# A change to a kernel

A Trainium2 kernel in raw Bass. Each change is traced through the code before it is run; then its result is given, and at the end why.

## The inputs

From the reference program:

~~~python
D_MODEL = 1024
BATCH = 1
SEQ = 512
DEPTH = 2
N_A_LAYERS = DEPTH // 2
N_B_LAYERS = DEPTH - N_A_LAYERS
S5_GROUP = 16
S5_GROUPS = D_MODEL // S5_GROUP
S5_STATE = 64
DT_MIN = 1e-3
DT_MAX = 1e-1
LAMBDA_RE_MAX = -1e-4
HEAD_DIM = 64
N_Q_HEADS = D_MODEL // HEAD_DIM
N_KV_HEADS = 4
Q_PER_KV = N_Q_HEADS // N_KV_HEADS
WINDOW = 128
BLOCK = 128
D_FF = 4 * D_MODEL
NORM_EPS = 1e-5
kernel_name = "yoco_s5_swa_sink_hybrid"
_drawn_inputs = setup_inputs
def setup_inputs(seed: int = 0) -> dict:
    key = jax.random.key(seed)
    ks = jax.random.split(key, 26)
    f32 = jnp.float32
    nrm = lambda k, shape, s: jax.random.normal(k, shape, f32) * s
    G, P, GC, D = S5_GROUPS, S5_STATE, S5_GROUP, D_MODEL
    HQ = N_Q_HEADS * HEAD_DIM
    HKV = N_KV_HEADS * HEAD_DIM
    x = jax.random.normal(ks[0], (BATCH, SEQ, D), f32)
    norm_mix = 1.0 + nrm(ks[1], (DEPTH, D), 0.02)
    norm_mlp = 1.0 + nrm(ks[2], (DEPTH, D), 0.02)
    norm_kv = 1.0 + nrm(ks[3], (D,), 0.02)
    norm_final = 1.0 + nrm(ks[4], (D,), 0.02)
    s5_a_re = -0.5 + nrm(ks[5], (N_A_LAYERS, G, P), 0.01)
    s5_a_im = (jnp.pi * jnp.arange(P, dtype=f32))[None, None, :] + nrm(ks[6], (N_A_LAYERS, G, P), 0.01)
    s5_log_dt = jax.random.uniform(ks[7], (N_A_LAYERS, G), f32, math.log(DT_MIN), math.log(DT_MAX))
    s5_b_re = nrm(ks[8], (N_A_LAYERS, G, P, GC), (2.0 * GC) ** -0.5)
    s5_b_im = nrm(ks[9], (N_A_LAYERS, G, P, GC), (2.0 * GC) ** -0.5)
    s5_c_re = nrm(ks[10], (N_A_LAYERS, G, GC, P), P ** -0.5)
    s5_c_im = nrm(ks[11], (N_A_LAYERS, G, GC, P), P ** -0.5)
    s5_d = nrm(ks[12], (N_A_LAYERS, D), 1.0)
    s5_w_glu = nrm(ks[13], (N_A_LAYERS, D, 2 * D), D ** -0.5)
    s5_b_glu = nrm(ks[14], (N_A_LAYERS, 2 * D), 0.01)
    w_kv = nrm(ks[15], (D, 2 * HKV), D ** -0.5)
    b_kv = nrm(ks[16], (2 * HKV,), 0.01)
    w_q = nrm(ks[17], (N_B_LAYERS, D, HQ), D ** -0.5)
    b_q = nrm(ks[18], (N_B_LAYERS, HQ), 0.01)
    sinks = nrm(ks[19], (N_B_LAYERS, N_Q_HEADS), 0.5)
    w_o = nrm(ks[20], (N_B_LAYERS, HQ, D), HQ ** -0.5)
    b_o = nrm(ks[21], (N_B_LAYERS, D), 0.01)
    w_mlp_in = nrm(ks[22], (DEPTH, D, D_FF), D ** -0.5)
    w_mlp_out = nrm(ks[23], (DEPTH, D_FF, D), D_FF ** -0.5)
    return {"x": x, "norm_mix": norm_mix, "norm_mlp": norm_mlp, "norm_kv": norm_kv,
            "norm_final": norm_final, "s5_a_re": s5_a_re, "s5_a_im": s5_a_im,
            "s5_log_dt": s5_log_dt, "s5_b_re": s5_b_re, "s5_b_im": s5_b_im,
            "s5_c_re": s5_c_re, "s5_c_im": s5_c_im, "s5_d": s5_d, "s5_w_glu": s5_w_glu,
            "s5_b_glu": s5_b_glu, "w_kv": w_kv, "b_kv": b_kv, "w_q": w_q, "b_q": b_q,
            "sinks": sinks, "w_o": w_o, "b_o": b_o, "w_mlp_in": w_mlp_in,
            "w_mlp_out": w_mlp_out}
def setup_inputs(seed=0):
    import zlib
    import numpy as np
    out = dict(_drawn_inputs(seed))
    spreads = {}
    factors = {'norm_mix': 6.371,
     'norm_kv': 8.0,
     'norm_final': 8.074,
     's5_a_re': 64.0,
     's5_b_glu': 8.0,
     'b_kv': 46.775,
     'b_q': 8.0,
     'sinks': 64.0,
     'b_o': 46.278}
    for name, (base, spread) in spreads.items():
        noise = np.random.default_rng([zlib.crc32(name.encode()), seed]).standard_normal(out[name].shape)
        drawn = base * np.exp(spread * noise) if base else spread * noise
        out[name] = __import__('jax').numpy.asarray(drawn.astype(out[name].dtype))
    for name, factor in factors.items():
        out[name] = (out[name] * factor).astype(out[name].dtype)
    return out
~~~

## The kernel

This version passes the check below. Parts that the changes do not touch are left out, as marked.

~~~python
from contextlib import ExitStack
import numpy as np
import concourse.bass as bass
from concourse import mybir
F32 = mybir.dt.float32
F32R = mybir.dt.float32r
ALU = mybir.AluOpType
ACT = mybir.ActivationFunctionType
AX = mybir.AxisListType
P = 128
D = 1024
L = 512
KT = D // P
FF = 4 * D
NB_FF = FF // D
EPS = 1e-5
J = 8
NK = L // J
C = 16
G = D // C
S = 64
GP = G // 2
OCT = 8
NO = G // OCT
OGP = OCT // 2
HD = 64
NQ = 16
NKV = 4
BLK = 128
NBLK = L // BLK
QUADS = 4
LAM_MAX = -1e-4
U_GLU = 0
U_MLP = (U_GLU + 2 * KT, U_GLU + 2 * KT + 2 * NB_FF * KT + 4 + 2 * KT)
U_KV = U_MLP[0] + 2 * NB_FF * KT
U_Q = U_KV + 4
U_O = U_Q + KT
NU = U_MLP[1] + 2 * NB_FF * KT
assert U_O + KT == U_MLP[1] and U_GLU == 0
PRM = {}
_at = 0
# ... lines 42 to 45 left out
N_PRM = _at
N_LAM = PRM["log_dt"][1]
NPOW = (J + 1) + J
CST = {}
# ... lines 50 to 53 left out
N_CST = _at
COL = {}
# ... lines 56 to 60 left out
N_COL = _at
H_MLP = (KT, KT + NB_FF * KT + KT)
H_O = KT + NB_FF * KT
SETUP_EXP, SETUP_PH, SETUP_POW, SETUP_MS = 4, 10, 25, 46
STAT_A = (1, 3, 4, 5)
TWO_PI = 6.283185
PI_ = 3.1415925
ROUND = 1.5 * 2.0 ** 23
def build(nc, panels, xu_d, x_d, prm_d, ddiag_d, cst_d, mask_d, col_d, out_d):
    ctx = ExitStack()
    with ctx:
        def sb(name, shape, dt=F32, where=ctx):
            return where.enter_context(nc.sbuf_tensor(name, shape, dt))
        def sem(name):
            return ctx.enter_context(nc.semaphore(name))
# ... lines 76 to 88 left out
        stat = sb("stat", [P, L])
        scol = sb("scol", [P, NBLK])
        gate_sb = sb("gate_sb", [P, 2])
        t1 = sb("t1", [P, L])
        t2 = sb("t2", [P, 2, L])
        s5 = ExitStack()
        prm = sb("prm", [P, N_PRM], where=s5)
        ddiag = sb("ddiag", [C, 2, GP, C], where=s5)
        small = sb("small", [P, 16, GP], where=s5)
        ph = sb("ph", [P, GP, NPOW], where=s5)
        mag = sb("mag", [P, GP, NPOW], where=s5)
        rnd = sb("rnd", [P, GP, NPOW], where=s5)
        l_im = sb("l_im", [P, GP, NPOW], where=s5)
        l_re = sb("l_re", [P, GP, NPOW], where=s5)
        nl_re = sb("nl_re", [P, GP, J + 1], where=s5)
        nl_im = sb("nl_im", [P, GP, J + 1], where=s5)
        x_re = sb("x_re", [P, GP, J], where=s5)
        x_im = sb("x_im", [P, GP, J], where=s5)
        cosk = sb("cosk", [P, GP, NK], where=s5)
        sink_ = sb("sink_", [P, GP, NK], where=s5)
        phk = t1.rearrange("p (g k) -> p g k", k=NK)
        phr = rstd.rearrange("p (g k) -> p g k", k=NK)
        rstd_u = sb("rstd_u", [P, 2, NK], where=s5)
        p_ri = sb("p_ri", [P, 2, 2, OGP, J, C], where=s5)
        u_sb = sb("u_sb", [P, 2, OCT, NK], where=s5)
        w_k = sb("w_k", [P, 2, OGP, J + 1, C], where=s5)
        w_ri = sb("w_ri", [P, 2, 2, OGP, J + 1, C], where=s5)
        v_ri = sb("v_ri", [P, 2, 2, OGP, P], where=s5)
        k_out = sb("k_out", [C, 2, OGP, P], where=s5)
        p_0 = sb("p_0", [P, 2, OGP, 2, 32], where=s5)
        toep = sb("toep", [P, 2, 2, OGP, P], where=s5)
        decay = sb("decay", [P, 2, 2, OGP, NK], where=s5)
        rc = sb("rc", [P, 2, OGP, NK], where=s5)
        rs = sb("rs", [P, 2, OGP, NK], where=s5)
        rb = sb("rb", [P, 2, OGP, NK], where=s5)
        st = sb("st", [P, 2, 2, OGP, NK + 1], where=s5)
        y_sb = sb("y_sb", [P, 2, OCT * NK], where=s5)
        xy = sb("xy", [P, G, NK], where=s5)
        s5.close()
        hid = sb("hid", [P, 2, 2, KT, L], F32R)
        over = ExitStack()
        act = sb("act", [P, 2, KT, L], F32R, where=over)
        over.close()
        over = ExitStack()
        qT = sb("qT", [P, KT, L], where=over)
        qstage = sb("qstage", [P, 2, 4, BLK], where=over)
        pT = sb("pT", [P, 2, 4, 2, BLK], where=over)
        o_sb = sb("o_sb", [P, 2, 4, HD], where=over)
        fill = sb("fill", [P, 32 * 256 - (KT * L + 2 * 4 * BLK + 2 * 4 * 2 * BLK + 2 * 4 * HD)], where=over)
        kT = sb("kT", [P, 2, BLK + L], where=over)
        v_sb = sb("v_sb", [P, 1 + NBLK, NKV * HD], where=over)
        s_sb = sb("s_sb", [P, 2, 4, 2 * BLK], where=over)
        mask = sb("mask", [P, NBLK, 2 * BLK], where=over)
        mx = sb("mx", [P, 2, 4], where=over)
        negm = sb("negm", [P, 2, 4], where=over)
        sm = sb("sm", [P, 2, 4], where=over)
        es = sb("es", [P, 2, 4], where=over)
        den = sb("den", [P, 2, 4], where=over)
        rden = sb("rden", [P, 2, 4], where=over)
        over.close()
        ps = ctx.enter_context(nc.psum_tensor("ps", [P, 8, 512], F32))
        s_lam, s_prm, s_cst, s_h, s_col, s_mask, s_dd = (sem(n) for n in (
            "lam_in", "prm_in", "cst_in", "h_in", "col_in", "mask_in", "ddiag_in"))
        s_xu = [sem(f"xu_in{c}") for c in range(4)]
        raw_in = [sem("raw_in0"), sem("raw_in1")]
        w_hi_done, w_split = sem("w_hi_done"), sem("w_split")
        unit_done, bank_free = sem("unit_done"), sem("bank_free")
        setup_v, setup_a = sem("setup_v"), sem("setup_a")
        frame_v, frame_a = sem("frame_v"), sem("frame_a")
        sq_ready, sq_used = sem("sq_ready"), sem("sq_used")
        zeroed, passed = sem("zeroed"), sem("passed")
        p_step, p_done, p_copied, w_copied = sem("p_step"), sem("p_done"), sem("p_copied"), sem("w_copied")
        u_step, u_done, u_copied = sem("u_step"), sem("u_done"), sem("u_copied")
        w_step, w_done = sem("w_step"), sem("w_done")
        t_mm, k_mm, b_mm, y_mm = sem("t_mm"), sem("k_mm"), sem("b_mm"), sem("y_mm")
        v_evac, k_evac, k_diag = sem("v_evac"), sem("k_evac"), sem("k_diag")
        b_read, rot, st_done = sem("b_read"), sem("rot"), sem("st_done")
        t_in = [sem("toep_in0"), sem("toep_in1")]
        gelu_done = sem("gelu_done")
        y_evac, y_turned = sem("y_evac"), sem("y_turned")
        y_hi, y_lo = sem("y_hi"), sem("y_lo")
        sig_done, glu_val = sem("sig_done"), sem("glu_val")
        h_added, sq_tmp, sq_acc = sem("h_added"), sem("sq_tmp"), sem("sq_acc")
        n_hi, n_lo = sem("n_hi"), sem("n_lo")
        stat_mm, stat_v, stat_a = sem("stat_mm"), sem("stat_v"), sem("stat_a")
        stat_col_mm, stat_c = sem("stat_col_mm"), sem("stat_c")
        hid_t, hid_sq, hid_hi, hid_lo = sem("hid_t"), sem("hid_sq"), sem("hid_hi"), sem("hid_lo")
        kv_tmp, kv_done, pads = sem("kv_tmp"), sem("kv_done"), sem("pads")
        q_tmp, q_done = sem("q_tmp"), sem("q_done")
        q_staged, s_mm, s_masked, m_step = sem("q_staged"), sem("s_mm"), sem("s_masked"), sem("m_step")
        p_exp, es_done, den_done, rden_done = sem("p_exp"), sem("es_done"), sem("den_done"), sem("rden_done")
        pt_mm, pt_v, pt_a = sem("pt_mm"), sem("pt_v"), sem("pt_a")
        o_mm, o_norm, ot_mm, ot_hi, ot_lo = sem("o_mm"), sem("o_norm"), sem("ot_mm"), sem("ot_hi"), sem("ot_lo")
        out_t, out_s = sem("out_tile"), sem("out_stored")
        def wait(eng, s, value):
            if not (isinstance(value, int) and value <= 0):
                eng.wait_ge(s, value)
        def C_(name):
            a, b = CST[name]
            return cst[:, a:b]
        def COLS(name):
            a, b = COL[name]
            return col[:, a:b]
        def PR(name):
            a, b = PRM[name]
            return prm[:, a:b]
        def octets(eng, stages, late=None):
            def step(o, par, c):
                for stage, lag in stages:
                    if lag in ("begin", "end"):
                        if c.get(lag) is not None:
                            stage(c[lag])
                    elif not isinstance(o, int) or 0 <= o - lag < NO:
                        stage(o - lag, (par - lag) % 2)
            for o in range(-2, 2):
                step(o, o, {"begin": 1, "end": 1} if o == 1 else {})
            with eng.Fori(1, NO // 2 - 1) as i:
                step(2 * i, 0, {"begin": i + 1})
                step(2 * i + 1, 1, {"end": i + 1})
            for o in range(NO - 2, NO + 2):
                if o == NO and late:
                    late()
                step(o, o, {})
        def swapped_first(ahead, here):
            def ahead_(o, q):
                if not (isinstance(o, int) and o in (1, 2)):
                    ahead(o, q)
            def here_(o, q):
                here(o, q)
                if isinstance(o, int) and o in (0, 1):
                    ahead(o + 1, 1 - q)
            return [(ahead_, -1), (here_, 0)]
        ident, ones = C_("ident"), C_("ones")
        block = ctx.enter_context(nc.Block())
        @block.sync
        def _(sp):
            sp.dma_start(prm[:, 0:N_LAM], prm_d[:, 0:N_LAM]).then_inc(s_lam, 16)
            sp.dma_start(cst[:], cst_d).then_inc(s_cst, 16)
            for c in range(4):
                part = slice(2 * c * OCT, (2 * c + 2) * OCT)
                sp.dma_start(xy[:, part, :], xu_d[:, part, :]).then_inc(s_xu[c], 16)
            sp.dma_start(prm[:, N_LAM:], prm_d[:, N_LAM:]).then_inc(s_prm, 16)
            sp.dma_start(ddiag[:], ddiag_d).then_inc(s_dd, 16)
            sp.dma_start(col[:], col_d).then_inc(s_col, 16)
            for s in range(2):
                sp.dma_start(raw[:, s, :], panels[s]).then_inc(raw_in[s], 16)
            sp.dma_start(h[:], x_d).then_inc(s_h, 16)
            def toeplitz(o, q):
                wait(sp, k_diag, o + 1)
                wait(sp, zeroed, 3)
                for j in range(J):
                    sp.dma_start(toep[j * C:(j + 1) * C, q, :, :, j * C:].rearrange("p e g n -> p (e g) n"),
                                 k_out[:, :, :, 0:(J - j) * C].rearrange("p e g n -> p (e g) n")
                                 ).then_inc(t_in[q], 16)
            def next_panels():
                for u in (2, 3):
                    wait(sp, w_split, u - 1)
                    sp.dma_start(raw[:, u % 2, :], panels[u]).then_inc(raw_in[u % 2], 16)
            octets(sp, [(toeplitz, 0)], late=next_panels)
            wait(sp, y_lo, KT)
            sp.dma_start(mask[:], mask_d).then_inc(s_mask, 16)
            with sp.Fori(2, NU // 2) as i:
                for s in range(2):
                    sp.wait_ge(w_split, 2 * i + s - 1)
                    sp.sem_inc(passed, 1)
                    sp.dma_start(raw[:, s, :], panels[2 * i + s]).then_inc(raw_in[s], 16)
            for m in range(KT):
                wait(sp, out_t, m + 1)
                sp.dma_start(out_d[m], h[:, m, :]).then_inc(out_s, 16)
            sp.wait_ge(out_s, 16 * KT)
        @block.gpsimd
        def _(pool):
            def gate():
                nc.gpsimd.tensor_tensor(gate_sb[:, 0:1], gate_sb[:, 1:2], gate_sb[:, 1:2], ALU.mult)
            nc.gpsimd.memset(gate_sb[:], 0.0).then_inc(zeroed, 1)
            wait(pool, zeroed, 1)
            nc.gpsimd.memset(st[:], 0.0).then_inc(zeroed, 1)
            nc.gpsimd.memset(toep[:], 0.0).then_inc(zeroed, 1)
            nc.gpsimd.memset(p_0[:], 0.0).then_inc(zeroed, 1)
            def readout(o, q):
                c_re = prm[:, bass.ds(PRM["c_re"][0] + o * OGP * C, OGP * C)].rearrange(
                    "p (g c) -> p g c", c=C).unsqueeze(2).to_broadcast([P, OGP, J + 1, C])
                c_im = prm[:, bass.ds(PRM["c_im"][0] + o * OGP * C, OGP * C)].rearrange(
                    "p (g c) -> p g c", c=C).unsqueeze(2).to_broadcast([P, OGP, J + 1, C])
                def lam(table):
                    return table[:, bass.ds(o * OGP, OGP), 0:J + 1].unsqueeze(3).to_broadcast([P, OGP, J + 1, C])
                wait(pool, w_done, 2 * o)
                gate()
                for i, (c, table) in enumerate(((c_re, l_re), (c_im, nl_im), (c_re, nl_im), (c_im, nl_re))):
                    nc.gpsimd.tensor_tensor(w_tmp[:, i], c, lam(table), ALU.mult).then_inc(w_step, 1)
                pool.wait_ge(w_step, 4 * o + 4)
                wait(pool, k_mm, o)
                wait(pool, w_copied, o)
                wait(pool, st_done, 2 * o - 2)
                gate()
                nc.gpsimd.tensor_tensor(w_k[:], w_tmp[:, 0:3:2], w_tmp[:, 1:4:2], ALU.add).then_inc(w_done, 1)
                r8 = mag[:, bass.ds(o * OGP, OGP), J:J + 1].to_broadcast([P, OGP, NK])
                for ri in range(2):
                    ins = nc.gpsimd.tensor_tensor(decay[:, q, ri], r8,
                                                  C_("keep").unsqueeze(1).to_broadcast([P, OGP, NK]), ALU.mult)
                ins.then_inc(w_done, 1)
            wait(pool, s_cst, 16)
            wait(pool, s_prm, 16)
            wait(pool, setup_v, SETUP_POW)
            wait(pool, setup_a, 3)
            readout(0, 0)
            wait(pool, sq_ready, NO)
            for o in range(NO):
                part = xy[:, o * OCT:(o + 1) * OCT, :]
                nc.gpsimd.tensor_tensor(part, part, PR("g_in")[:, o * OCT:(o + 1) * OCT].unsqueeze(2).to_broadcast(
                    [P, OCT, NK]), ALU.mult).then_inc(u_step, 1)
            readout(1, 1)
            with pool.Fori(1, NO // 2) as i:
                readout(2 * i, 0)
                readout(2 * i + 1, 1)
            wait(pool, w_done, 2 * NO)
            wait(pool, p_done, 2 * NO)
            def split(u, s):
                pool.wait_ge(raw_in[s % 2], 16 * (u // 2 + 1) if isinstance(u, int) else 8 * (u - s) + 16 * (s // 2 + 1))
                wait(pool, unit_done, u - 3)
                gate()
                nc.gpsimd.tensor_scalar(w_hi[:, s, :], raw[:, s % 2, :], 1.0, 0.0, ALU.mult, ALU.add
                                        ).then_inc(w_hi_done, 1)
                pool.wait_ge(w_hi_done, u + 1)
                nc.gpsimd.tensor_tensor(w_lo[:, s, :], raw[:, s % 2, :], w_hi[:, s, :].bitcast(F32),
                                        ALU.subtract).then_inc(w_split, 1)
            for s in range(4):
                split(s, s)
            with pool.Fori(1, NU // 4) as i:
                for s in range(4):
                    split(4 * i + s, s)
        @block.scalar
        def _(a):
            act_fn = nc.scalar.activation
            wait(a, s_lam, 16)
            act_fn(small[:, 0], PR("log_dt"), ACT.Exp).then_inc(setup_a, 1)
            wait(a, setup_v, SETUP_EXP)
            act_fn(small[:, 4], small[:, 3], ACT.Tanh, scale=0.5).then_inc(setup_a, 1)
# ... lines 327 to 329 left out
            act_fn(l_re[:], ph[:], ACT.Sin, scale=PI_).then_inc(setup_a, 1)
            for o in range(NO):
                wait(a, s_xu[o // 2], 16)
                wait(a, sq_used, o - 1)
# ... lines 334 to 337 left out
            def frame(c):
                wait(a, frame_v, 5 * c + 3)
                pairs = bass.ds(8 * c, 8)
                act_fn(sink_[:, pairs], phk[:], ACT.Sin, scale=TWO_PI).then_inc(frame_a, 1)
                act_fn(cosk[:, pairs], phk[:], ACT.Sin, scale=PI_).then_inc(frame_a, 1)
            def copy_u(o, q):
                wait(a, u_done, o + 1)
                wait(a, y_mm, o - 1)
                act_fn(u_sb[:, q].rearrange("p g k -> p (g k)"),
                       xy[:, bass.ds(o * OCT, OCT), :].rearrange("p g k -> p (g k)"), ACT.Copy).then_inc(u_copied, 1)
                if isinstance(o, int) and o == 0:
                    frame(0)
            def copy_w(o, q):
                wait(a, w_done, 2 * o + 1)
                wait(a, y_mm, o - 1)
                act_fn(w_ri[:, q].rearrange("p r g j c -> p (r g j c)"),
                       w_k[:].rearrange("p r g j c -> p (r g j c)"), ACT.Copy).then_inc(w_copied, 1)
            def evacuate_v(o, q):
                wait(a, t_mm, o + 1)
                act_fn(v_ri[:, q].rearrange("p r g n -> p r (g n)"), ps[:, 0:2, :], ACT.Copy).then_inc(v_evac, 1)
            def evacuate_k(o, q):
                wait(a, k_mm, o + 1)
                wait(a, t_in[1 - q], 16 * J * ((o + 1) // 2))
                for e in range(2):
                    act_fn(k_out[:, e].rearrange("p g n -> p (g n)"), ps[32 * e:32 * e + C, 2, :],
                           ACT.Copy).then_inc(k_evac, 1)
            def copy_p(o, q):
                wait(a, p_done, 2 * o + 2)
                wait(a, zeroed, 4)
                wait(a, k_mm, o)
                for e in range(2):
                    r = slice(64 * e, 64 * e + 64)
                    act_fn(p_0[r, :, :, e, 0:C], p_ri[r, q, :, :, J - 1, :], ACT.Copy).then_inc(p_copied, 1)
            y_rows = y_sb[0:NK].rearrange("p a n -> p (a n)")
            def evacuate_y(o, q):
                wait(a, y_mm, o + 1)
                wait(a, y_turned, o)
                for e in range(2):
                    act_fn(y_rows.rearrange("p (j g e c) -> p e g j c", j=J, g=OGP, e=2)[:, e],
                           ps[0:NK, 5 + e, :].rearrange("p (g j c) -> p g j c", j=J, c=C), ACT.Copy).then_inc(y_evac, 1)
            def gelu(o, q):
                wait(a, y_turned, o + 1)
                act_fn(xy[:, bass.ds(o * OCT, OCT), :].rearrange("p g k -> p (g k)"), ps[:, 7, :],
                       ACT.Gelu_apprx_tanh).then_inc(gelu_done, 1)
            ahead, here = swapped_first(evacuate_v, evacuate_k)
            octets(a, [(copy_p, 0), (copy_u, 0), (evacuate_y, 2), ahead, (copy_w, 0), here, (frame, "begin"), (gelu, 2)])
            for o in range(NO):
                wait(a, gelu_done, o + 1)
                act_fn(hid[:, 0, 0, o, :], xy[:, o * OCT:(o + 1) * OCT, :].rearrange("p g k -> p (g k)"),
                       ACT.Copy).then_inc(y_hi, 1)
            def norm_hi(added, m, outs):
                wait(a, h_added, added)
                for g, dst in outs:
                    act_fn(dst[:, 0, bass.ds(m, 1), :].rearrange("p a n -> p (a n)"),
                           h[:, bass.ds(m, 1), :].rearrange("p a n -> p (a n)"),
                           ACT.Copy, scale=col[:, bass.ds(COL[g][0] + m, 1)]).then_inc(n_hi, 1)
            def root(n):
                wait(a, stat_v, 2 * n + 2)
                act_fn(rstd[:], stat[:], ACT.Sqrt).then_inc(stat_a, 1)
# ... lines 397 to 404 left out
            def mlp(layer):
                n0 = H_MLP[layer]
                root(0 if layer == 0 else 2)
                def hidden(b, par):
                    for m in range(KT):
                        n = NB_FF * KT * layer + KT * b + m
                        a.wait_ge(hid_sq, n + 1)
                        act_fn(hid[:, par, 0, m, :], t2[:, m % 2, :], ACT.Copy).then_inc(hid_hi, 1)
# ... lines 413 to 422 left out
            def stage(Q):
                u, n, q = Q // NBLK, Q % NBLK, Q % 2
                wait(a, q_done, 2 * u + 2)
                wait(a, pads, 1)
                wait(a, s_mm, Q - 1)
                for e in range(2):
                    r = slice(64 * e, 64 * e + 64)
                    act_fn(qstage[r, q, e:e + 3:2, :], qT[r, 2 * u:2 * u + 2, bass.ds(n * BLK, BLK)],
                           ACT.Copy, scale=HD ** -0.5).then_inc(q_staged, 1)
            def exps(Q):
                u, n, q = Q // NBLK, Q % NBLK, Q % 2
                a.wait_ge(m_step, 4 * Q + 4)
                act_fn(es[:, q, :], sm[:, q, :], ACT.Exp).then_inc(es_done, 1)
                for i in range(4):
                    act_fn(s_sb[:, q, i, :], s_sb[:, q, i, :], ACT.Exp, bias=negm[:, q, i:i + 1],
                           accum_out=den[:, q, i:i + 1]).then_inc(p_exp, 1)
            def turned(Q):
                u, n, q = Q // NBLK, Q % NBLK, Q % 2
                a.wait_ge(pt_mm, Q + 1)
                act_fn(pT[:, q, 0:2].rearrange("p i b n -> p (i b n)"), ps[:, 4, :], ACT.Copy).then_inc(pt_a, 1)
            def o_hi(Q):
                u, n, q = Q // NBLK, Q % NBLK, Q % 2
                a.wait_ge(ot_mm, Q + 1)
                act_fn(hid[:, 1, 0, 2 * u:2 * u + 2, bass.ds(n * BLK, BLK)],
                       ps[:, 7, q * 256:q * 256 + 256].rearrange("p (t n) -> p t n", t=2),
                       ACT.Copy).then_inc(ot_hi, 1)
            stage(0)
            skewed([(turned, 2), (stage, -1), (o_hi, 3), (exps, 0)])
            with a.Fori(0, KT) as m:
                norm_hi(H_O + 1 + m, m, [("g_mlp1", act)])
            mlp(1)
            root(3)
        @block.vector
        def _(v):
            tt, ts, stt = nc.vector.tensor_tensor, nc.vector.tensor_scalar, nc.vector.scalar_tensor_tensor
            count = [0]
            def link(ins):
                count[0] += 1
                ins.then_inc(setup_v, 1)
                v.wait_ge(setup_v, count[0])
            def sm_(i):
                return small[:, i]
            def turns(dst, tmp):
                link(ts(tmp, dst, ROUND, ROUND, ALU.add, ALU.subtract))
                link(tt(dst, dst, tmp, ALU.subtract))
            nc.vector.memset(acc[:], 0.0).then_inc(sq_acc, 1)
            nc.vector.memset(stat[:], 0.0).then_inc(bank_free, 4)
            wait(v, s_lam, 16)
            wait(v, s_cst, 16)
            re, im = sm_(1), PR("a_im")
            link(ts(re, PR("a_re"), LAM_MAX, None, ALU.min))
            wait(v, setup_a, 1)
            link(tt(sm_(2), im, sm_(0), ALU.mult))
            link(tt(sm_(3), re, sm_(0), ALU.mult))
            power = C_("pow").unsqueeze(1).to_broadcast([P, GP, NPOW])
            link(tt(mag[:], sm_(3).unsqueeze(2).to_broadcast([P, GP, NPOW]), power, ALU.mult))
            assert count[0] == SETUP_EXP
            link(ts(sm_(2), sm_(2), 1.0 / (2.0 * np.pi), None, ALU.mult))
            turns(sm_(2), sm_(5))
            link(tt(ph[:], sm_(2).unsqueeze(2).to_broadcast([P, GP, NPOW]), power, ALU.mult))
            turns(ph[:], rnd[:])
            assert count[0] == SETUP_PH
            link(ts(sm_(6), sm_(2), float(J), None, ALU.mult))
            turns(sm_(6), sm_(5))
            wait(v, setup_a, 5)
            link(ts(sm_(7), sm_(4), -1.0, 1.0, ALU.mult, ALU.add))
            link(nc.vector.reciprocal(sm_(7), sm_(7)))
            link(stt(sm_(7), sm_(4), 2.0, sm_(7), ALU.mult, ALU.mult))
            sh1 = l_re[:, :, 1:2].rearrange("p g a -> p (g a)")
            link(stt(sm_(8), sh1, -2.0, sh1, ALU.mult, ALU.mult))
            link(stt(sm_(9), sm_(8), 1.0, sm_(7), ALU.add, ALU.mult))
            link(tt(sm_(9), sm_(9), sm_(8), ALU.add))
            link(tt(l_re[:], l_re[:], l_re[:], ALU.mult))
            link(ts(l_re[:], l_re[:], -2.0, 1.0, ALU.mult, ALU.add))
            link(tt(l_re[:], l_re[:], mag[:], ALU.mult))
            link(tt(l_im[:], l_im[:], mag[:], ALU.mult))
            link(ts(nl_re[:], l_re[:, :, 0:J + 1], -1.0, None, ALU.mult))
            link(ts(nl_im[:], l_im[:, :, 0:J + 1], -1.0, None, ALU.mult))
            assert count[0] == SETUP_POW
            li1 = l_im[:, :, 1:2].rearrange("p g a -> p (g a)")
            link(tt(sm_(5), re, re, ALU.mult))
            link(tt(sm_(10), im, im, ALU.mult))
            link(tt(sm_(5), sm_(5), sm_(10), ALU.add))
            link(nc.vector.reciprocal(sm_(5), sm_(5)))
            link(tt(sm_(10), sm_(9), re, ALU.mult))
            link(tt(sm_(11), li1, im, ALU.mult))
            link(tt(sm_(10), sm_(10), sm_(11), ALU.add))
            link(tt(sm_(10), sm_(10), sm_(5), ALU.mult))
            link(tt(sm_(12), li1, re, ALU.mult))
            link(tt(sm_(13), sm_(9), im, ALU.mult))
            link(tt(sm_(12), sm_(12), sm_(13), ALU.subtract))
            link(tt(sm_(12), sm_(12), sm_(5), ALU.mult))
            f_re = sm_(10).unsqueeze(2).to_broadcast([P, GP, J])
            f_im = sm_(12).unsqueeze(2).to_broadcast([P, GP, J])
            lr, li = l_re[:, :, J + 1:], l_im[:, :, J + 1:]
            tmp = rnd[:, :, 0:J]
            link(tt(x_re[:], lr, f_re, ALU.mult))
            link(tt(tmp, li, f_im, ALU.mult))
            link(tt(x_re[:], x_re[:], tmp, ALU.subtract))
            link(tt(x_im[:], lr, f_im, ALU.mult))
            link(tt(tmp, li, f_re, ALU.mult))
            link(tt(x_im[:], x_im[:], tmp, ALU.add))
            wait(v, sq_used, NO)
            link(nc.vector.tensor_reduce(rstd_u[:, 0], ps[:, 7, :].rearrange("p (g k) -> p k g", k=NK), AX.X, ALU.add))
            link(ts(rstd_u[:, 0], rstd_u[:, 0], 1.0 / D, EPS, ALU.mult, ALU.add))
            link(nc.vector.reciprocal(rstd_u[:, 1], rstd_u[:, 0]))
            assert count[0] == SETUP_MS
            wait(v, setup_a, 6)
            wait(v, s_dd, 16)
            wait(v, s_prm, 16)
            def frame(c):
                pairs = bass.ds(8 * c, 8)
                wait(v, frame_a, 2 * c)
                tt(phk[:], small[:, 6, pairs].unsqueeze(2).to_broadcast([P, 8, NK]),
                   C_("chunk").unsqueeze(1).to_broadcast([P, 8, NK]), ALU.mult).then_inc(frame_v, 1)
                v.wait_ge(frame_v, 5 * c + 1)
                ts(phr[:], phk[:], ROUND, ROUND, ALU.add, ALU.subtract).then_inc(frame_v, 1)
                v.wait_ge(frame_v, 5 * c + 2)
                tt(phk[:], phk[:], phr[:], ALU.subtract).then_inc(frame_v, 1)
            def frame_end(c):
                pairs = bass.ds(8 * c, 8)
                v.wait_ge(frame_a, 2 * c + 2)
                tt(cosk[:, pairs], cosk[:, pairs], cosk[:, pairs], ALU.mult).then_inc(frame_v, 1)
                v.wait_ge(frame_v, 5 * c + 4)
                ts(cosk[:, pairs], cosk[:, pairs], -2.0, 1.0, ALU.mult, ALU.add).then_inc(frame_v, 1)
            def project(o, q):
                def b(name):
                    return prm[:, bass.ds(PRM[name][0] + o * OGP * C, OGP * C)].rearrange(
                        "p (g c) -> p g c", c=C).unsqueeze(2).to_broadcast([P, OGP, J, C])
                def x(table):
                    return table[:, bass.ds(o * OGP, OGP), :].unsqueeze(3).to_broadcast([P, OGP, J, C])
                wait(v, p_done, 2 * o)
                for i, (bb, xx) in enumerate((("b_re", x_re), ("b_im", x_im), ("b_re", x_im), ("b_im", x_re))):
                    tt(p_tmp[:, i], b(bb), x(xx), ALU.mult).then_inc(p_step, 1)
            def first_frame(o, q):
                if isinstance(o, int) and o == 0:
                    frame(0)
            def project_sum(o, q):
                v.wait_ge(p_step, 4 * o + 4)
                wait(v, t_mm, o - 1)
                wait(v, p_copied, 2 * o - 2)
                tt(p_ri[:, q, 0], p_tmp[:, 0], p_tmp[:, 1], ALU.subtract).then_inc(p_done, 1)
                tt(p_ri[:, q, 1], p_tmp[:, 2], p_tmp[:, 3], ALU.add).then_inc(p_done, 1)
            def inputs(o, q):
                wait(v, u_step, o + 1)
                part = xy[:, bass.ds(o * OCT, OCT), :]
                tt(part, part, rstd_u[:, 0].unsqueeze(1).to_broadcast([P, OCT, NK]), ALU.mult).then_inc(u_done, 1)
            def skip_connection(o):
                wait(v, k_evac, 2 * o + 2)
                tt(k_out[:, :, :, 0:C], k_out[:, :, :, 0:C],
                   ddiag[:, :, bass.ds(o * OGP, OGP), :], ALU.add).then_inc(k_diag, 1)
            def run_states(o, q):
                first = isinstance(o, int) and o == 0
                if first:
                    frame_end(0)
                    skip_connection(o)
                cos = cosk[:, bass.ds(o * OGP, OGP), :].rearrange("p g k -> p (g k)").unsqueeze(1).to_broadcast([P, 2, OGP * NK])
                sin = sink_[:, bass.ds(o * OGP, OGP), :].rearrange("p g k -> p (g k)").unsqueeze(1).to_broadcast([P, 2, OGP * NK])
                def flat(t):
                    return t.rearrange("p r g k -> p r (g k)")
                b = ps[:, 4, :].rearrange("p (r n) -> p r n", r=2)
                if isinstance(o, int) and o % 2 == 0:
                    v.wait_ge(frame_v, 5 * (o // 2) + 5)
                wait(v, st_done, 2 * o)
                wait(v, b_mm, o + 1)
                tt(flat(rc[:]), b, cos, ALU.mult).then_inc(rot, 1)
                tt(flat(rs[:]), b, sin, ALU.mult).then_inc(b_read, 1)
                v.wait_ge(rot, 6 * o + 1)
                v.wait_ge(b_read, o + 1)
                tt(rb[:, 0], rc[:, 0], rs[:, 1], ALU.add).then_inc(rot, 1)
                tt(rb[:, 1], rc[:, 1], rs[:, 0], ALU.subtract).then_inc(rot, 1)
                v.wait_ge(rot, 6 * o + 3)
                v.wait_ge(w_done, 2 * o + 2)
                nc.vector.tensor_tensor_scan(rb[:].rearrange("p r g k -> p (r g k)"),
                                             decay[:, q].rearrange("p r g k -> p (r g k)"),
                                             rb[:].rearrange("p r g k -> p (r g k)"),
                                             0.0, ALU.mult, ALU.add).then_inc(rot, 1)
                v.wait_ge(rot, 6 * o + 4)
                tt(flat(rc[:]), flat(rb[:]), cos, ALU.mult).then_inc(rot, 1)
                tt(flat(rs[:]), flat(rb[:]), sin, ALU.mult).then_inc(rot, 1)
                v.wait_ge(rot, 6 * o + 6)
                wait(v, zeroed, 3)
                wait(v, y_mm, o - 1)
                tt(st[:, q, 0, :, 1:], rc[:, 0], rs[:, 1], ALU.subtract).then_inc(st_done, 1)
                tt(st[:, q, 1, :, 1:], rs[:, 0], rc[:, 1], ALU.add).then_inc(st_done, 1)
                if not first:
                    skip_connection(o)
            octets(v, [(project_sum, -1), (inputs, -1), (first_frame, 0), (frame, "begin"), (project, -2),
                       (run_states, 0),
                       (frame_end, "end")])
            for o in range(NO):
                wait(v, y_hi, o + 1)
                tt(hid[:, 0, 1, o, :], xy[:, o * OCT:(o + 1) * OCT, :].rearrange("p g k -> p (g k)"),
                   hid[:, 0, 0, o, :].bitcast(F32), ALU.subtract).then_inc(y_lo, 1)
            def tile(t, m):
                return t[:, bass.ds(m, 1), :].rearrange("p a n -> p (a n)")
            def normed(added, norm, n_base, m, outs):
                v.wait_ge(h_added, added)
                tt(t1[:], tile(h, m), tile(h, m), ALU.mult).then_inc(sq_tmp, 1)
                v.wait_ge(sq_tmp, norm * KT + m + 1)
                v.wait_ge(sq_acc, norm * (KT + 1) + m + 1)
                tt(acc[:], acc[:], t1[:], ALU.add).then_inc(sq_acc, 1)
                for i, (g, dst) in enumerate(outs):
                    v.wait_ge(n_hi, n_base + i + 1)
                    stt(tile(dst[:, 1], m), tile(h, m), col[:, bass.ds(COL[g][0] + m, 1)],
                        tile(dst[:, 0], m).bitcast(F32), ALU.mult, ALU.subtract).then_inc(n_lo, 1)
            def inverse(n, cols=False):
                wait(v, stat_mm, n + 1)
                if cols:
                    wait(v, stat_col_mm, 1)
                ts(stat[:], ps[:, 7, :], 1.0 / D, EPS, ALU.mult, ALU.add).then_inc(stat_v, 1)
                if cols:
                    ts(scol[:], ps[:, 6, 0:NBLK], 1.0 / D, EPS, ALU.mult, ALU.add).then_inc(stat_c, 1)
                wait(v, stat_v, 2 * n + 1)
                nc.vector.reciprocal(stat[:], stat[:]).then_inc(stat_v, 1)
                nc.vector.memset(acc[:], 0.0).then_inc(sq_acc, 1)
                if cols:
                    v.wait_ge(stat_c, 1)
                    nc.vector.reciprocal(scol[:], scol[:]).then_inc(stat_c, 1)
            wait(v, s_h, 16)
            wait(v, s_col, 16)
            with v.Fori(0, KT // 2) as i:
                for e in range(2):
                    m = 2 * i + e
                    v.wait_ge(sig_done, m + 1)
                    v.wait_ge(sq_acc, m + 1)
                    stt(t1[:], ps[:, 2 * e, :], col[:, bass.ds(COL["b_val"][0] + m, 1)], t2[:, e, :],
                        ALU.add, ALU.mult).then_inc(bank_free, 2)
                    v.wait_ge(bank_free, 4 + 2 * m + 2)
                    hv = tile(h, m).rearrange("p (k j) -> p j k", j=J)
                    tt(hv, t1[:].rearrange("p (j k) -> p j k", j=J), hv, ALU.add).then_inc(h_added, 1)
                    normed(m + 1, 0, m, m, [("g_mlp0", act)])
            def mlp(layer):
                base, n0, norm = U_MLP[layer], H_MLP[layer], 2 * layer
                inverse(norm)
                wait(v, stat_a, STAT_A[norm])
                def hidden(b, par):
                    for m in range(KT):
                        U = base + m + (0 if isinstance(b, int) and b == 0 else 2 * KT * b - KT)
                        n = NB_FF * KT * layer + KT * b + m
                        v.wait_ge(unit_done, U + 1)
                        stt(t1[:], ps[:, m % 4, :], 0.0, rstd[:], ALU.max, ALU.mult).then_inc(bank_free, 1)
                        v.wait_ge(bank_free, 4 + U + 1)
                        tt(t2[:, m % 2, :], t1[:], t1[:], ALU.mult).then_inc(hid_sq, 1)
                        v.wait_ge(hid_hi, n + 1)
                        tt(hid[:, par, 1, m, :], t2[:, m % 2, :], hid[:, par, 0, m, :].bitcast(F32),
                           ALU.subtract).then_inc(hid_lo, 1)
                def output(b, last):
                    U0 = base + 2 * KT * b + (KT if last else 2 * KT)
                    a0 = n0 + KT * b
                    with v.Fori(0, KT // 4) as i:
                        for s in range(4):
                            m = 4 * i + s
                            v.wait_ge(unit_done, U0 + 1 + m)
                            v.wait_ge(h_added, a0 + m)
                            tt(tile(h, m), ps[:, s, :], tile(h, m), ALU.add).then_inc(bank_free, 1)
                            v.wait_ge(bank_free, 4 + U0 + 1 + m)
                            v.sem_inc(h_added, 1)
                            if last and layer == 0:
                                normed(a0 + m + 1, 1, KT + 2 * m, m, [("g_kv", act), ("g_q", hid[:, 0])])
                            elif last:
                                normed(a0 + m + 1, 3, 4 * KT, m, [])
                hidden(0, 0)
                with v.Fori(0, NB_FF // 2 - 1) as i:
                    hidden(2 * i + 1, 1)
                    output(2 * i, False)
                    hidden(2 * i + 2, 0)
                    output(2 * i + 1, False)
                hidden(NB_FF - 1, 1)
                output(NB_FF - 2, False)
                output(NB_FF - 1, True)
            mlp(0)
            inverse(1, cols=True)
            wait(v, stat_a, STAT_A[1])
            nc.vector.memset(kT[:, :, 0:BLK], 0.0).then_inc(pads, 1)
            nc.vector.memset(v_sb[:, 0, :], 0.0).then_inc(pads, 1)
            for t in range(2):
                wait(v, unit_done, U_KV + t + 1)
                wait(v, kv_done, t)
                tt(t1[:], ps[:, t, :], rstd[:], ALU.mult).then_inc(bank_free, 1)
                wait(v, bank_free, 4 + U_KV + t + 1)
                ts(kT[:, t, BLK:], t1[:], COLS("b_k")[:, t:t + 1], None, ALU.add).then_inc(kv_done, 1)
            wait(v, unit_done, U_KV + 4)
            for n in range(NBLK):
                stt(v_sb[:, 1 + n, :], ps[:, 2 + n // 2, (n % 2) * 2 * P:(n % 2 + 1) * 2 * P], rcol[:, n:n + 1],
                    COLS("b_v"), ALU.mult, ALU.add).then_inc(kv_done, 1)
            v.wait_ge(kv_done, 2 + NBLK)
            v.sem_inc(bank_free, 2)
            wait(v, kv_done, 2 + NBLK)
            nc.vector.memset(qstage[:], 0.0).then_inc(pads, 1)
            def queries(m):
                v.wait_ge(unit_done, U_Q + 1 + m)
                tt(t1[:], ps[:, 2 + m % 2, :], rstd[:], ALU.mult).then_inc(bank_free, 1)
                v.wait_ge(bank_free, 4 + U_Q + 1 + m)
                ts(qT[:, m, :], t1[:], COLS("b_q")[:, m:m + 1], None, ALU.add).then_inc(q_done, 1)
                v.wait_ge(q_done, m + 1)
            queries(0)
            queries(1)
            wait(v, s_mask, 16)
            def maxima(Q):
                u, n, q = Q // NBLK, Q % NBLK, Q % 2
                sink = COLS("sink")[:, 4 * u:4 * u + 4]
                v.wait_ge(s_mm, Q + 1)
                tt(s_sb[:, q], ps[:, 0:2, :].rearrange("p a (i n) -> p (a i) n", n=2 * BLK),
                   mask[:, bass.ds(n, 1), :].to_broadcast([P, 4, 2 * BLK]), ALU.add).then_inc(s_masked, 1)
# ... lines 728 to 734 left out
            def denominators(Q):
                u, n, q = Q // NBLK, Q % NBLK, Q % 2
                v.wait_ge(p_exp, 4 * Q + 4)
                tt(den[:, q], den[:, q], es[:, q], ALU.add).then_inc(den_done, 1)
                v.wait_ge(den_done, Q + 1)
                nc.vector.reciprocal(rden[:, q], den[:, q]).then_inc(rden_done, 1)
            def turned(Q):
                u, n, q = Q // NBLK, Q % NBLK, Q % 2
                v.wait_ge(pt_mm, Q + 1)
                ts(pT[:, q, 2:4].rearrange("p i b n -> p (i b n)"), ps[:, 5, :], 1.0, None, ALU.mult).then_inc(pt_v, 1)
            def normalize(Q):
                u, n, q = Q // NBLK, Q % NBLK, Q % 2
                v.wait_ge(o_mm, Q + 1)
                v.wait_ge(rden_done, Q + 1)
                tt(o_sb[:, q], ps[:, 6, q * 256:q * 256 + 256].rearrange("p (i d) -> p i d", d=HD),
                   rden[:, q].unsqueeze(2).to_broadcast([P, 4, HD]), ALU.mult).then_inc(o_norm, 1)
            def o_low(Q):
                u, n, q = Q // NBLK, Q % NBLK, Q % 2
                v.wait_ge(ot_hi, Q + 1)
                tt(hid[:, 1, 1, 2 * u:2 * u + 2, bass.ds(n * BLK, BLK)],
                   ps[:, 7, q * 256:q * 256 + 256].rearrange("p (t n) -> p t n", t=2),
                   hid[:, 1, 0, 2 * u:2 * u + 2, bass.ds(n * BLK, BLK)].bitcast(F32),
                   ALU.subtract).then_inc(ot_lo, 1)
            def next_queries(Q):
                if Q % 2 == 0 and 2 + Q // 2 < KT:
                    queries(2 + Q // 2)
            skewed([(turned, 2), (maxima, 0), (normalize, 2), (denominators, 1), (o_low, 3), (next_queries, 0)])
# ... lines 762 to 776 left out
        def _(pe):
            mm, turn = nc.tensor.matmul, nc.tensor.transpose
            wait(pe, s_cst, 16)
            for o in range(NO):
                wait(pe, sq_ready, o + 1)
                mm(ps[:, 7, :], C_("same_step"), y_sb[:, o % 2, :], start=(o == 0), stop=(o == NO - 1)
                   ).then_inc(sq_used, 1)
            def fold(o, q):
                wait(pe, p_done, 2 * o + 2)
                wait(pe, v_evac, o)
                for ri in range(2):
                    for g in range(OGP):
                        last = turn(ps[:, ri, g * P:(g + 1) * P], p_ri[:, q, ri, g].rearrange("p j c -> p (j c)"), ident)
                last.then_inc(t_mm, 1)
            def sums(o, q):
                wait(pe, v_evac, o + 1)
                wait(pe, u_copied, o + 1)
                wait(pe, b_read, o)
                for g in range(OGP):
                    for e in range(2):
                        for ri in range(2):
                            last = mm(ps[64 * e:64 * e + 64, 4, (ri * OGP + g) * NK:(ri * OGP + g + 1) * NK],
                                      v_ri[:, q, ri, g, 64 * e:64 * e + 64], u_sb[:, q, 2 * g + e, :],
                                      start=True, stop=True)
                last.then_inc(b_mm, 1)
            def lags(o, q):
                wait(pe, w_done, 2 * o + 1)
                wait(pe, p_copied, 2 * o + 2)
                wait(pe, k_evac, 2 * o)
                pe.sem_inc(passed, 1)
                for g in range(OGP):
                    for ri in range(2):
                        last = mm(ps[0:64, 2, g * P:(g + 1) * P], p_0[:, ri, g].rearrange("p e c -> p (e c)"),
                                  w_k[:, ri, g, 0:J, :].rearrange("p j c -> p (j c)"), start=(ri == 0), stop=(ri == 1))
                last.then_inc(k_mm, 1)
# ... lines 812 to 827 left out
            def turn_y(o, q):
                wait(pe, y_evac, 2 * o + 2)
                wait(pe, gelu_done, o)
                pe.sem_inc(passed, 1)
                for j in range(J):
                    last = turn(ps[:, 7, j * NK:(j + 1) * NK],
                                y_sb[0:NK].rearrange("p a n -> p (a n)")[:, j * P:(j + 1) * P], ident[0:NK, 0:NK])
                last.then_inc(y_turned, 1)
            def later_sums(o, q):
                if not (isinstance(o, int) and o == 0):
                    sums(o, q)
            def lags_then_sums(o, q):
                lags(o, q)
                if isinstance(o, int) and o == 0:
                    sums(o, q)
            ahead, here = swapped_first(fold, lags_then_sums)
            octets(pe, [ahead, (later_sums, 0), here, (turn_y, 2), (outputs, 1)])
            def unit(U, s, x, ready=None, tiles=range(KT), bank=None, free=None):
                bank = s if bank is None else bank
                if tiles[0] == 0:
                    pe.wait_ge(w_split, U + 1)
# ... lines 849 to 870 left out
            def units(n, U0, x, ready=None):
                with pe.Fori(0, n // 4) as i:
                    for s in range(4):
                        unit(U0 + 4 * i + s, s, x, ready)
            def stats(norm):
                wait(pe, sq_acc, (norm + 1) * (KT + 1))
                mm(ps[:, 7, :], ones, acc[:], start=True, stop=True).then_inc(stat_mm, 1)
            def mlp(layer):
                base = U_MLP[layer]
                n_lo0 = 0 if layer == 0 else 3 * KT
                paired(base, 0, act, (n_lo, n_lo0 + 1))
                stats(2 * layer)
                paired(base + 2, 2, act, (n_lo, n_lo0 + 1))
                units(4, base + 4, act)
                def second(b, U0, par):
                    pe.wait_ge(hid_lo, NB_FF * KT * layer + KT * b + KT)
                    units(KT, U0, hid[:, par])
# ... lines 888 to 917 left out
            def query_unit(m, tiles):
                unit(U_Q + m, m % 4, hid[:, 0], (n_lo, KT + 2, 2), tiles, bank=2 + m % 2,
                     free=(bank_free, U_Q + m + 3))
            def out_unit(m, tiles):
                free = ((bank_free, U_O + m + 3), (bank_free, U_O + m + 3), (s_masked, QUADS * NBLK),
                        (s_masked, QUADS * NBLK))[m]
                wait(pe, ot_lo, NBLK * (tiles[-1] // 2 + 1))
                unit(U_O + m, m, hid[:, 1], None, tiles, bank=(m + 2) % 4, free=free)
# ... lines 926 to 929 left out
            def scores(Q):
                u, n, q = Q // NBLK, Q % NBLK, Q % 2
                wait(pe, q_staged, 2 * Q + 2)
                wait(pe, s_masked, Q)
                wait(pe, kv_done, 2 + NBLK)
                wait(pe, pads, 3)
                wait(pe, bank_free, 4 + U_Q)
                for i in range(4):
                    last = mm(ps[:, i // 2, (i % 2) * 2 * BLK:(i % 2 + 1) * 2 * BLK], qstage[:, q, i, :],
                              kT[:, u // 2, bass.ds(n * BLK, 2 * BLK)], start=True, stop=True)
                last.then_inc(s_mm, 1)
            def turn_p(Q):
                u, n, q = Q // NBLK, Q % NBLK, Q % 2
                pe.wait_ge(p_exp, 4 * Q + 4)
                wait(pe, pt_a, Q)
                wait(pe, pt_v, Q)
                for i in range(4):
                    for b in range(2):
                        at = (i % 2) * 2 * BLK + b * BLK
                        last = turn(ps[:, 4 + i // 2, at:at + BLK], s_sb[:, q, i, b * BLK:(b + 1) * BLK], ident)
                last.then_inc(pt_mm, 1)
# ... lines 951 to 962 left out
            def turn_o(Q):
                u, n, q = Q // NBLK, Q % NBLK, Q % 2
                pe.wait_ge(o_norm, Q + 1)
                wait(pe, ot_lo, Q)
                for t in range(2):
                    last = turn(ps[:, 7, q * 256 + t * P:q * 256 + (t + 1) * P],
                                o_sb[:, q, 2 * t:2 * t + 2, :].rearrange("p e d -> p (e d)"), ident)
                last.then_inc(ot_mm, 1)
            early, middle = range(0, 4), range(4, 6)
            beside = {Q: [(query_unit, 2 + (Q + 1) // 2, first_half if Q % 2 else second_half)]
                      for Q in range(2 * (KT - 2) - 1)}
            last_quad = QUADS * NBLK - 1
# ... lines 975 to 979 left out
            def dense(Q):
                for work, m, tiles in beside.get(Q, []):
                    work(m, tiles)
# ... lines 983 to 990 left out
def skewed(stages):
    last = QUADS * NBLK
    longest = max(lag for _, lag in stages if lag is not None)
    for Q in range(last + longest):
        for stage, lag in stages:
            if lag is None:
                stage(Q)
            elif 0 <= Q - lag < last:
                stage(Q - lag)
def _feature_rows(a):
    return a.T.reshape(KT, P, L).transpose(1, 0, 2)
def _panels(w):
    n = w.shape[1] // P
    return w.reshape(KT, P, n, P).transpose(2, 1, 0, 3).reshape(n, P, KT * P)
def kernel(**inputs):
# ... lines 1006 to 1009 left out
    def states(a):
        a = a.reshape((GP, 2, S) + a.shape[2:])
        return np.moveaxis(a, 0, 2).reshape((P, GP) + a.shape[3:])
    def cols(a):
        return a.reshape(-1, P).T
    def rows(a):
        return np.broadcast_to(a, (P, a.size))
# ... lines 1017 to 1022 left out
    def mlp(layer):
        w_in = _panels(f["w_mlp_in"][layer])
        w_out = [_panels(f["w_mlp_out"][layer][b * D:(b + 1) * D]) for b in range(NB_FF)]
        order = [w_in[0:KT]]
        for b in range(1, NB_FF):
            order += [w_in[b * KT:(b + 1) * KT], w_out[b - 1]]
        order.append(w_out[NB_FF - 1])
        return [p for block in order for p in block]
# ... lines 1031 to 1053 left out
    keep[0] = 0
    step = np.arange(P) // C
    cst = np.concatenate([
        rows(np.concatenate([np.arange(J + 1), np.arange(J)[::-1]])), rows(np.arange(NK)), rows(keep),
        step[:, None] == step[None, :], np.eye(P), np.ones((P, P))], axis=1).astype(np.float32)
    back = np.arange(BLK)[:, None] + BLK - np.arange(2 * BLK)[None, :]
    inside = (back >= 0) & (back < BLK)
# ... lines 1061 to 1069 left out
    aps = [nc.dram_tensor(k, v.shape, F32, kind="ExternalInput").ap() for k, v in arrays.items()]
    out = nc.dram_tensor("out", (KT, P, L), F32, kind="ExternalOutput").ap()
# ... lines 1072 to 1075 left out
~~~

## The check

Each version is built for the chip and then run in the instruction-level simulator with its race detector on. The run must end, and the outputs must be finite and agree with the reference within bounds. A version can fail by a data race, a semaphore race, a deadlock, NaN or inf, wrong values, a read of memory that it has not written, or a refusal by the build. The simulator fills memory that was never written with NaN and refuses most reads of bytes that still belong to an earlier tile. The race detector takes semaphore waits and drains, with what follows from them, as order. Queue order serves between TensorE's matmuls and transposes, except in the row-tile case below; on another engine it does not order a compute instruction's write after an earlier compute instruction's read, whatever the distance. It also counts as data races, when nothing orders them, two engines on one PSUM bank and 32-partition quadrant, reads included; two matmuls from different row tiles of one tiling mode into one bank and quadrant; and two Pool instructions in which different Q7 cores both read or both write the same 16 partitions, the cores being counted from each operand's start partition. A wait on an engine's compute instruction covers its earlier compute instructions. Most reads of SBUF or PSUM bytes last written under another tensor's name are refused, padding included.

## Change 1, to the kernel above

~~~diff
--- before.py
+++ after.py
@@ -201,14 +201,14 @@
                     elif not isinstance(o, int) or 0 <= o - lag < NO:
                         stage(o - lag, (par - lag) % 2)
             for o in range(-2, 2):
-                step(o, o, {"begin": 1, "end": 1} if o == 1 else {})
+                step(o, o, {"begin": 1} if o == 1 else {})
             with eng.Fori(1, NO // 2 - 1) as i:
-                step(2 * i, 0, {"begin": i + 1})
-                step(2 * i + 1, 1, {"end": i + 1})
+                step(2 * i, 0, {"end": i})
+                step(2 * i + 1, 1, {"begin": i + 1})
             for o in range(NO - 2, NO + 2):
                 if o == NO and late:
                     late()
-                step(o, o, {})
+                step(o, o, {"end": o // 2} if o == NO - 2 else {})
         def swapped_first(ahead, here):
             def ahead_(o, q):
                 if not (isinstance(o, int) and o in (1, 2)):
@@ -545,6 +545,7 @@
                 tt(cosk[:, pairs], cosk[:, pairs], cosk[:, pairs], ALU.mult).then_inc(frame_v, 1)
                 v.wait_ge(frame_v, 5 * c + 4)
                 ts(cosk[:, pairs], cosk[:, pairs], -2.0, 1.0, ALU.mult, ALU.add).then_inc(frame_v, 1)
+                v.wait_ge(frame_v, 5 * c + 5)
             def project(o, q):
                 def b(name):
                     return prm[:, bass.ds(PRM[name][0] + o * OGP * C, OGP * C)].rearrange(
@@ -581,8 +582,6 @@
                 def flat(t):
                     return t.rearrange("p r g k -> p r (g k)")
                 b = ps[:, 4, :].rearrange("p (r n) -> p r n", r=2)
-                if isinstance(o, int) and o % 2 == 0:
-                    v.wait_ge(frame_v, 5 * (o // 2) + 5)
                 wait(v, st_done, 2 * o)
                 wait(v, b_mm, o + 1)
                 tt(flat(rc[:]), b, cos, ALU.mult).then_inc(rot, 1)
@@ -608,8 +607,7 @@
                 if not first:
                     skip_connection(o)
             octets(v, [(project_sum, -1), (inputs, -1), (first_frame, 0), (frame, "begin"), (project, -2),
-                       (run_states, 0),
-                       (frame_end, "end")])
+                       (frame_end, "end"), (run_states, 0)])
             for o in range(NO):
                 wait(v, y_hi, o + 1)
                 tt(hid[:, 0, 1, o, :], xy[:, o * OCT:(o + 1) * OCT, :].rearrange("p g k -> p (g k)"),
~~~

### Trace

1. Hunks in order.
 - Hunk 1, `octets`: the int step o=1 keeps `"begin": 1` and loses `"end": 1`. In the Fori, `end` i goes to step 2i and `begin` i+1 to step 2i+1. The tail gains `{"end": 3}` at o=6. It touches `frame`/`frame_end` and with them `phk` (t1), `phr` (rstd), `cosk`, `sink_`, `frame_v` and `frame_a`.
 - Hunk 2, `frame_end`: adds `v.wait_ge(frame_v, 5 * c + 5)`.
 - Hunk 3, `run_states`: removes the wait `5 * (o // 2) + 5` that existed for even int o.
 - Hunk 4, the vector stage list: `(frame_end, "end")` moves in front of `(run_states, 0)`.

2. Which frames are made, and when? NO = 1024/16/8 = 8, so `eng.Fori(1, NO // 2 - 1)` runs i = 1, 2 (steps 2,3 and 4,5), and the tail is steps 6 to 9.
 Before: frame 1 ran at step 1, frame 2 from step 2 to 3, frame 3 from step 4 to 5.
 After: begins are frame 1 at step 1, frame 2 at step 3 (i=1) and frame 3 at step 5 (i=2). Ends are frame 1 at step 2 (i=1), frame 2 at step 4 (i=2) and frame 3 at step 6. Frame 0 still begins in `first_frame` or `copy_u(0)` and ends inside `run_states(0)`. GP = 32 pairs at 8 per frame is four frames; each begins once and ends once.

3. Is each frame finished before its first use? `run_states(o)` reads `cosk[:, bass.ds(o * OGP, OGP)]` with OGP = 4, so frame c serves octets 2c and 2c+1. First uses are octet 0 (frame 0), 2 (frame 1), 4 (frame 2) and 6 (frame 3). In steps 2, 4 and 6 `frame_end` stands before `run_states` in the list. In step 0, `if first: frame_end(0)` precedes the reads. The order of the list is what closes this.

4. Removed wait. It covered int o = 0 and o = 6, on values 5 and 20. `frame_end(0)` now waits 5 and `frame_end(3)` waits 20 itself. For octets 2 and 4, inside the loop, it waits 10 and 15. On the vector engine, issue order alone gives no visibility of an earlier write to a read right after it, as the Trainium skill's VectorE page states, so these waits matter. The final `ts` on `cosk` carries the increment that brings `frame_v` to exactly 5c+5, and the new wait follows it directly. `sink_` is written by the scalar engine; `v.wait_ge(frame_a, 2 * c + 2)` covers both activations of frame c. Octets 3, 5 and 7 read tables that were waited for one step earlier.

5. Semaphore counts. `frame_v` by hand:
 - step 0: `frame(0)` gives 3 and `frame_end(0)` gives 5;
 - step 1: `frame(1)` gives 8, with waits at 6 and 7;
 - step 2: `frame_end(1)` waits 9, reaches 10 and waits 10;
 - step 3: `frame(2)` waits 11 and 12, reaches 13;
 - step 4: 15; step 5: 18; step 6: 20.
 The scalar waits `5 * c + 3` are 3, 8, 13 and 18, which match. Could a begin overlap the previous end and fill a count? The order is strictly begin c, end c, begin c+1 on one engine, so no. `frame_a` reaches 2, 4, 6 and 8 after the four scalar frames. Vector waits 2c+2 at the ends, and `wait(v, frame_a, 2 * c)` at the next begin is already met.

6. Deadlock at the moved begins? Scalar and vector must agree on the step. The scalar list has `(frame, "begin")` and no `"end"`, so it follows the same begins: steps 1, 3 and 5.
 Middle trip: vector step 4 now stops in `frame_end(2)` until `frame_a` is 6, which is scalar step 3's `frame(2)`. Before that, scalar step 3 needs:
 - `copy_p(3)`: p_done 8, from `project_sum(3)` in vector step 2;
 - `copy_u(3)`: u_done 4, from vector step 2, and y_mm 2;
 - `evacuate_y(1)`: y_mm 2;
 - `evacuate_v(4)`: t_mm 5, whose `fold(4)` needs p_done 10, from `project_sum(4)` early in vector step 3;
 - `copy_w(3)`: w_done 7;
 - `evacuate_k(3)`: k_mm 4 and `t_in[0]` at 256. Those copies are toeplitz(2), after k_diag 3 from vector `run_states(2)`.
 Pool `readout(3)` needs k_mm 3, w_copied 3 and st_done 4, all from step 2 or earlier. None of these needs vector step 4, so there is no cycle there.

7. Does the scalar frame itself wait too long? Scalar `frame(2)` needs `frame_v` 13. Vector step 3 issues `frame(2)` after only `project_sum(4)` and `inputs(4)`. `project_sum(4)` waits t_mm 3 and p_copied 6, both from step 2 or earlier. `inputs(4)` waits u_step 5, from Pool's unrolled loop. That closes the other direction. For the last frame, vector step 6 waits frame_a 8 from scalar step 5 with the same dependencies shifted by two. The body of `outputs` is partly left out, but the change alters nothing it signals; its place in PE's step list is unaltered.

8. Do buffers lose an ordering that the earlier `frame_end` supplied? The vector wait on frame_a used to come at the end of steps 1, 3 and 5, ahead of the next step's `project_sum` and `project`. Now those run before it.
 - `project_sum(o)` writes `p_ri[:, q]`, last read by `fold(o-2)` and `copy_p(o-2)`. It waits t_mm o-1 and p_copied 2o-2, which are exactly those.
 - `project(o)` overwrites `p_tmp`, with `wait(v, p_done, 2 * o)` covering `project_sum(o-1)`.
 - `inputs` waits u_step, and its slice has no earlier scalar reader left since `wait(v, sq_used, NO)`.
 The `p_tmp` declaration is left out; no claim rests on its placement.

9. The rest of `run_states` in steps 1, 3 and 5. `rc`/`rs` are guarded by st_done 2o, `decay` by w_done 2o+2, `st` by y_mm o-1, and `k_out` by k_evac 2o+2, whose activations waited on the copies out of it. Bank 4 reads follow b_mm o+1, and `sums` waits b_read. Each is guarded by its own count, not by the frame wait.

10. `phk` and `phr` reuse. `frame(2)` rewrites `phk` after frame_a 4, so both scalar reads of frame 1 are over. `phr` was last read by the vector subtraction raising `frame_v` to 8; the vector engine has waited 10 by then. At step 3 the scalar engine writes `cosk` pairs 16 to 23 while `run_states(3)` reads pairs 12 to 15, so those are disjoint. At step 5 it is 24 to 31 against 20 to 23, disjoint again. After the octets, `t1` is rewritten only past the frame_a 8 wait.

11. Does the scalar engine lose cover by meeting the frame_v wait later? `u_sb` and `w_ri` use y_mm o-1, `v_ri` uses t_mm o+1 (PE issues `fold(o)` after `sums(o-2)`), `p_0` uses k_mm o, and `y_sb` uses y_turned o. None needs frame_v.

12. Legality. `frame_end(i)` uses `bass.ds(8*i, 8)` with i up to 2, and `frame(i+1)` reaches 24 to 31 of 32. The tail passes the int 3. No tensor or operand form is new.

13. Weighing: no fault was found. The riskiest access is the read of `cosk`/`sink_` by `run_states(2c)` right after the moved `frame_end`, closed by the added `v.wait_ge(frame_v, 5 * c + 5)` together with `v.wait_ge(frame_a, 2 * c + 2)`. The forecast is that the version passes.

Verdict before the run: it passes the check (chance of passing: 95 in 100).

### Result

The version passed the check.

## Why change 1 passed

A near version failed with a data race:

~~~text
RaceCondition: Single-core race (core 0)
READ(cosk) without proper synchronization with prior op WRITE(cosk) which is DVE instruction #110, but this READ is only synchronized with DVE instructions through #109.
Prior Instruction I-1515 : DVE TensorScalarPtr wait:S[frame_v]>=R[DVE_tmp_1512] out=[dt.float32@cosk_set:R[DVE_tmp_1508][[2048, 128], [1, 512]]] in=[dt.float32@cosk_set:R[DVE_tmp_1508][[2048, 128], [1, 512]], -2, 1] op0=AluOpType.mult reverse0=False op1=AluOpType.add reverse1=False apply_transpose=False is_tensor_scalar_addr=False is_scalar_tensor_tensor=False is_tensor_tensor_scan=False negate_second_output=False  update:S[frame_v]++1
[cut]
~~~

From that version to this one:

~~~diff
--- before.py
+++ after.py
@@ -546,4 +546,5 @@
                 v.wait_ge(frame_v, 5 * c + 4)
                 ts(cosk[:, pairs], cosk[:, pairs], -2.0, 1.0, ALU.mult, ALU.add).then_inc(frame_v, 1)
+                v.wait_ge(frame_v, 5 * c + 5)
             def project(o, q):
                 def b(name):
@@ -582,6 +583,4 @@
                     return t.rearrange("p r g k -> p r (g k)")
                 b = ps[:, 4, :].rearrange("p (r n) -> p r n", r=2)
-                if isinstance(o, int) and o % 2 == 0:
-                    v.wait_ge(frame_v, 5 * (o // 2) + 5)
                 wait(v, st_done, 2 * o)
                 wait(v, b_mm, o + 1)
~~~

The tightest place is octets 2 and 4. There `frame_end` now stands directly before `run_states`, whose first `tt` reads `cosk` just after `frame_end`'s last `ts` wrote it. The added `v.wait_ge(frame_v, 5 * c + 5)` waits for exactly that `ts`: 10 for frame 1, 15 for frame 2.

The near version lacks this wait. Its only wait on that `ts` is guarded by `isinstance(o, int) and o % 2 == 0`. Inside `Fori`, `o` is `2 * i`, not an int, so the wait is never emitted for octets 2 and 4.

The message fits. The write is DVE #110, the `-2, 1` `ts` with a register offset, and the read is synchronized only through #109. The reader is not named; likely it is the `cos` multiply of `run_states(2)`.

The unmodified kernel had the same int-only guard. There `frame_end(1)` ended step 1, and in step 2 `project(4)` waited `p_done` 8. That count is met by `project_sum(3)`, issued after the `ts`, and a wait on an engine's compute instruction covers its earlier compute instructions.

The deciding rule, that vector issue order alone does not make a same-engine write visible to a read, is in the Trainium skill's VectorE page and is confirmed by the message.

On a chip. No chip run of this version is shown, and a pass in the simulator leaves that open.

The trace in hindsight. Step 4 decided it: it puts the added wait on the last `cosk` write and notes that octets 2 and 4 lie inside the loop.

Step 3 is false in "The order of the list is what closes this." List order gives only issue order; the near version's message shows the read of `cosk` unsynchronized with the `ts`. What closes it is `v.wait_ge(frame_v, 5 * c + 5)`.

The recounted values hold: `frame_v` 5, 8, 10, 13, 15, 18, 20, the scalar waits 3, 8, 13, 18, and `t_in[0]` 256.

Steps 6 and 7 leaned on the body of `outputs`, step 8 on the left-out scalar square lines for `xy`, and step 11 on `outputs` for other readers. The pass settles these for the simulator.

To carry over. When a producer is moved directly before its consumer on the vector engine, check that a wait on the producer's last write is emitted in the loop trips too, since a guard on `isinstance(o, int)` drops it there.
